# A change to a kernel

A Trainium2 kernel in Tile for eight cores. Each change is traced through the code before it is run; then its result is given, and at the end why.

## The inputs

From the reference program:

~~~python
D_MODEL = 1024
BATCH = 1
SEQ = 1024
DEPTH = 1
MLSTM_HEADS = 4
MLSTM_HEAD_DIM = D_MODEL // MLSTM_HEADS
MLSTM_WIDTH = MLSTM_HEADS * MLSTM_HEAD_DIM
MLSTM_CONV = 4
MLSTM_CHUNK = 128
ATTN_GROUPS = ((128, 1), (512, 4), (2048, 16))
ATTN_HEADS_PER_GROUP = 8
ATTN_HEAD_DIM = 64
ATTN_N_GROUPS = len(ATTN_GROUPS)
ATTN_HEADS = ATTN_N_GROUPS * ATTN_HEADS_PER_GROUP
ATTN_WIDTH = ATTN_HEADS * ATTN_HEAD_DIM
ATTN_OUT = ATTN_HEADS_PER_GROUP * ATTN_HEAD_DIM
ATTN_BLOCK = 128
N_BUCKETS = 32
MAX_DISTANCE = 2048
D_FF = -(-8 * D_MODEL // (3 * 256)) * 256
EPS = 1e-6
IN_SIZES = (MLSTM_WIDTH, MLSTM_WIDTH, MLSTM_WIDTH, 2 * MLSTM_HEADS, MLSTM_WIDTH,
            ATTN_WIDTH, ATTN_WIDTH, ATTN_WIDTH, 2 * D_MODEL)
IN_WIDTH = sum(IN_SIZES)
kernel_name = "hybrid_mlstm_dilated_swa_gated"
_drawn_inputs = setup_float32
def setup_float32(seed: int = 0) -> dict:
    key = jax.random.key(0)
    ks = jax.random.split(key, 20)
    nrm = lambda k, shape, scale: jax.random.normal(k, shape, jnp.float32) * scale
    x = jax.random.normal(ks[0], (BATCH, SEQ, D_MODEL), jnp.float32)
    norm_mix_g = 1.0 + nrm(ks[1], (DEPTH, D_MODEL), 0.02)
    w_in = nrm(ks[2], (DEPTH, D_MODEL, IN_WIDTH), D_MODEL ** -0.5)
    ig_bias = nrm(ks[3], (DEPTH, MLSTM_HEADS), 0.1)
    fg_bias = jnp.linspace(3.0, 6.0, MLSTM_HEADS, dtype=jnp.float32)[None] + nrm(ks[4], (DEPTH, MLSTM_HEADS), 0.1)
    b_gate_if = jnp.concatenate([ig_bias, fg_bias], axis=-1)
    conv_w = nrm(ks[5], (DEPTH, MLSTM_CONV, 2 * MLSTM_WIDTH), MLSTM_CONV ** -0.5)
    conv_b = nrm(ks[6], (DEPTH, 2 * MLSTM_WIDTH), 0.02)
    mlstm_norm_g = 1.0 + nrm(ks[7], (DEPTH, MLSTM_WIDTH), 0.02)
    w_proj_a = nrm(ks[8], (DEPTH, MLSTM_WIDTH, D_MODEL), MLSTM_WIDTH ** -0.5)
    w_proj_b = nrm(ks[9], (DEPTH, ATTN_OUT, D_MODEL), ATTN_OUT ** -0.5)
    w_out = nrm(ks[10], (DEPTH, D_MODEL, D_MODEL), D_MODEL ** -0.5)
    norm_ffn_g = 1.0 + nrm(ks[11], (DEPTH, D_MODEL), 0.02)
    w_gate = nrm(ks[12], (DEPTH, D_MODEL, D_FF), D_MODEL ** -0.5)
    w_up = nrm(ks[13], (DEPTH, D_MODEL, D_FF), D_MODEL ** -0.5)
    w_down = nrm(ks[14], (DEPTH, D_FF, D_MODEL), D_FF ** -0.5)
    rel_bias = nrm(ks[15], (N_BUCKETS, ATTN_HEADS), 0.5)
    norm_final_g = 1.0 + nrm(ks[16], (D_MODEL,), 0.02)
    return {"x": x, "norm_mix_g": norm_mix_g, "w_in": w_in, "b_gate_if": b_gate_if,
            "conv_w": conv_w, "conv_b": conv_b, "mlstm_norm_g": mlstm_norm_g,
            "w_proj_a": w_proj_a, "w_proj_b": w_proj_b, "w_out": w_out,
            "norm_ffn_g": norm_ffn_g, "w_gate": w_gate, "w_up": w_up, "w_down": w_down,
            "rel_bias": rel_bias, "norm_final_g": norm_final_g}
def setup_float32(seed=0):
    import zlib
    import numpy as np
    out = dict(_drawn_inputs(seed))
    spreads = {}
    factors = {'norm_mix_g': 4.859,
     'conv_b': 64.0,
     'mlstm_norm_g': 22.676,
     'norm_ffn_g': 10.653,
     'norm_final_g': 23.332}
    for name, (base, spread) in spreads.items():
        noise = np.random.default_rng([zlib.crc32(name.encode()), seed]).standard_normal(out[name].shape)
        drawn = base * np.exp(spread * noise) if base else spread * noise
        out[name] = __import__('jax').numpy.asarray(drawn.astype(out[name].dtype))
    for name, factor in factors.items():
        out[name] = (out[name] * factor).astype(out[name].dtype)
    return out
def setup_inputs():
    return {k: jnp.asarray(v).astype(jnp.bfloat16) for k, v in setup_float32(0).items()}
~~~

## The kernel

This version passes the check below. Parts that the changes do not touch are left out, as marked.

~~~python
import contextlib
import math
import ml_dtypes
import numpy as np
import concourse.bass as bass
import concourse.tile as tile
from concourse import mybir
from concourse.replica_groups import get_cc_xor_peer_info, get_hbm_peer
BF = mybir.dt.bfloat16
F32 = mybir.dt.float32
ALU = mybir.AluOpType
ACTF = mybir.ActivationFunctionType
AX = mybir.AxisListType
S = 1024
D = 1024
KT = 8
EPS = 1e-6
NEG = -30000.0
C_V = 2048
C_IF = 3072
C_O = 3080
C_QA = 4104
C_KA = 5640
C_VA = 7176
C_G = 8712
DFF = 2816
NFF = DFF // 128
GROUPS = [list(range(8))]
def input_shard_spec():
    return {}
def _bucket(n):
    n = np.asarray(n)
    nf = np.maximum(n, 1).astype(np.float32)
    large = 16 + (np.log(nf / np.float32(16)) / np.float32(math.log(2048 / 16)) * np.float32(16)).astype(np.int32)
    large = np.minimum(large, 31)
    return np.where(n < 16, n, large)
# ... lines 37 to 49 left out
def kernel(tc: tile.TileContext, ins: dict, outs: list) -> None:
    with tc.manual_schedule():
        _kernel(tc, ins, outs)
def _kernel(tc, ins, outs):
# ... lines 54 to 66 left out
    scr_f = nc.dram_tensor("scr_f", [128, 1152], BF)
    scr_v = nc.dram_tensor("scr_v", [1024, 128], BF)
# ... lines 69 to 72 left out
    def kx(ap):
        return ap.rearrange("(k p) c -> p k c", p=128)
    issued = []
    def wdma(out, in_, depth=3):
        i = nc.sync.dma_start(out=out, in_=in_)
        if len(issued) >= depth:
            tc.add_manual_dep(
                i.ins, issued[-depth].ins.name,
                mybir.DependencyInfo(mybir.DependencyClass.Sync, mybir.DependencyReason.DATA), reason="bounded queue",
            )
        issued.append(i)
    def wload(dst, src, kt, step=2, depth=3):
        for k0 in range(0, kt, step):
            k1 = min(k0 + step, kt)
            wdma(dst[:, k0:k1, :], kx(src[k0 * 128 : k1 * 128, :]), depth)
    with contextlib.ExitStack() as es:
# ... lines 89 to 91 left out
        def psg(shape, dt=F32, name="g"):
            return ps.tile(shape, dt, tag="g", bufs=5, name=name)
        idb = cpool.tile([128, 128], BF, name="idb")
        idf = cpool.tile([128, 128], F32, name="idf")
        ones128 = cpool.tile([128, 128], F32, name="ones128")
        onb = cpool.tile([128, 128], BF, name="onb")
        nhalf = cpool.tile([128, 4], F32, name="nhalf")
        cols = cpool.tile([128, 16], F32, name="cols")
        xoT = cpool.tile([128, KT, 128], BF, name="xoT")
        rG = cpool.tile([128, 2, 8, 128], BF, name="rG")
        rA = cpool.tile([128, 8, 2, 128], BF, name="rA")
        ryb = cpool.tile([64, 8, 128], BF, name="ryb")
        wb = cpool.tile([128, 4, D], BF, name="wb")
        p1 = es.enter_context(contextlib.ExitStack())
        a1 = p1.enter_context(tc.sbuf_pool(name="a1", bufs=1))
        aX = es.enter_context(tc.sbuf_pool(name="aX", bufs=1, side="right"))
        qx = aX.tile([128, 8320], BF, tag="x", name="qx")
# ... lines 109 to 112 left out
        xts = [a0.tile([128, D], BF, name=f"xt{t}") for t in range(8)]
        gr = a0.tile([16, 128], BF, name="gr")
        cpr = a0.tile([5, 384], BF, name="cpr")
        tabr = a0.tile([32, 3, 8], BF, name="tabr")
        sel = a0.tile([33, 1152], BF, name="sel")
        wA = wpool.tile([128, KT, 768], BF, tag="w", name="wA")
        wB = wpool.tile([128, KT, 834], BF, tag="w", name="wB")
        wk, watt, wq = wA[:, :, 0:128], wA[:, :, 128:512], wA[:, :, 512:768]
        wv, wva, wo, wg = wB[:, :, 0:130], wB[:, :, 130:322], wB[:, :, 322:578], wB[:, :, 578:834]
        wif = aH.tile([128, KT, 8], BF, name="wif")
        own_s = pid_s * 128
        oth_s = (pid_s // 2) * 256 + 128 - (pid_s % 2) * 128
        nc.vector.memset(onb[:], 1.0)
        nc.vector.memset(ones128[:], 1.0)
        nc.sync.dma_start(out=idb[:], in_=c_idb[:])
        dmy = cpool.tile([128, 4], F32, name="dmy")
        nc.scalar.dma_start(out=gr[0:8, :], in_=ins["norm_mix_g"][0].rearrange("(k p) -> k p", p=128))
        nc.scalar.dma_start(out=gr[8:16, :], in_=ins["norm_ffn_g"][0].rearrange("(k p) -> k p", p=128))
        for t in range(8):
            nc.sync.dma_start(out=xts[t][:], in_=x[t * 128 : (t + 1) * 128, :])
            if t == 0:
                nc.scalar.activation(dmy[:], ones128[:, 0:4], ACTF.Square)
            if t == 3:
                nc.scalar.dma_start(out=idf[:], in_=c_f32[:, 0:128])
        att_cols = ((C_KA, 0), (C_KA, 1), (C_QA, 0), (C_QA, 1), (C_QA, 2), (C_KA, 2))
        for j in (0, 1, 4, 5, 2, 3):
            base, g = att_cols[j]
            wdma(watt[:, :, 64 * j : 64 * j + 64], kx(w_in[:, bass.ds(pid_s * 64 + (base + 512 * g), 64)]))
        wdma(wk, kx(w_in[:, bass.ds(own_s + 1024, 128)]))
        nc.sync.dma_start(out=wif[:], in_=kx(w_in[:, C_IF : C_IF + 8]))
        for i, o in enumerate((own_s + 1024, own_s, oth_s)):
            nc.sync.dma_start(out=cpr[0:4, 128 * i : 128 * i + 128], in_=ins["conv_w"][0][:, bass.ds(o, 128)])
            nc.sync.dma_start(out=cpr[4:5, 128 * i : 128 * i + 128], in_=ins["conv_b"][:, bass.ds(o, 128)])
        wdma(wv[:, :, 0:128], kx(w_in[:, bass.ds(own_s + C_V, 128)]))
        nc.gpsimd.dma_start(out=tabr[:], in_=ins["rel_bias"][:, :].rearrange("b (g h) -> b g h", g=3))
        nc.gpsimd.dma_start(out=sel[:], in_=c_sel[:])
        hT = aH.tile([128, KT, S + 4], BF, name="hT")
        rb = aH.tile([128, S + 4], F32, name="rb")
        kraw = a1.tile([128, S + 4], BF, tag="kx", name="kraw")
        k_own = a1.tile([128, S], BF, name="k_own")
        k_oth = a1.tile([128, S], BF, name="k_oth")
        v_own = a1.tile([128, 8, 129], BF, name="v_own")
        v_oth = a1.tile([128, 8, 129], BF, name="v_oth")
        va = aH.tile([128, 8, 256], BF, name="va")
        va12 = aH.tile([128, 2, 8, 128], BF, name="va12")
        msgA = a1.tile([128, 8, 2, 128], BF, name="msgA")
        nc.gpsimd.memset(nhalf[:], -0.5)
        nc.gpsimd.memset(hT[:, :, 0:4], 0.0)
        nc.gpsimd.memset(rb[:, 0:4], 0.0)
        nc.gpsimd.memset(kraw[:, 0:4], 0.0)
        bias2 = aH.tile([128, 64, 2], BF, name="bias2")
        nc.gpsimd.memset(bias2[:], NEG)
        nc.gpsimd.memset(v_own[:, :, 128:129], 1.0)
        cc1 = p1.enter_context(
            tc.collective(
                replica_groups=GROUPS, shared_outs=[rG[:], rA[:], ryb[:], k_oth[:], v_oth[:]], sems=6
            )
        )
        nc.gpsimd.memset(va[:, :, 192:256], 1.0)
        nc.gpsimd.memset(msgA[:], 0.0)
        nc.gpsimd.memset(va12[:, :, :, 64:128], 1.0)
        warm = psg([128, 128], name="warm")
        for i in range(32):
            nc.tensor.matmul(warm[:], lhsT=onb[:], rhs=onb[:], start=True, stop=True)
        pgr = psg([128, 16], BF, name="pgr")
        nc.tensor.transpose(pgr[:], gr[:], idb[0:16, 0:16])
        nc.vector.tensor_copy(cols[:], pgr[:])
        ss = a1.tile([128, 8], F32, name="ss")
        rT = a1.tile([128, 8], F32, name="rT")
        def hts(k, a, n):
            return hT[:, k, 4 + a : 4 + a + n]
        def xsquare(t):
            junk = a0.tile([128, D], BF, tag="junk", bufs=1, name="junk")
            nc.scalar.activation(junk[:], xts[t][:], ACTF.Square, accum_out=ss[:, t : t + 1])
        def xquarter(qd):
            for h in range(2):
                pt = psg([128, 4, 256], BF, name="pt")
                for u in range(2):
                    for kk in range(4):
                        k = 4 * h + kk
                        nc.tensor.transpose(
                            pt[:, kk, u * 128 : (u + 1) * 128], xts[2 * qd + u][:, k * 128 : (k + 1) * 128], idb[:]
                        )
                nc.vector.tensor_tensor(
                    hT[:, 4 * h : 4 * h + 4, 4 + qd * 256 : 4 + (qd + 1) * 256], pt[:],
                    cols[:, 4 * h : 4 * h + 4].unsqueeze(2).to_broadcast([128, 4, 256]), ALU.mult,
                )
        def token_scale(n):
            s4 = slice(4 * n, 4 * n + 4)
            nc.gpsimd.tensor_scalar(rT[:, s4], ss[:, s4], 1.0 / D, EPS, ALU.mult, ALU.add)
            nc.gpsimd.tensor_tensor(rT[:, s4], rT[:, s4], nhalf[:], ALU.pow)
        def token_bcast(n):
            prb = psg([128, 512], name="prb")
            for t in range(4):
                nc.tensor.matmul(
                    prb[:, t * 128 : (t + 1) * 128], lhsT=rT[:, 4 * n + t : 4 * n + t + 1].to_broadcast([128, 128]),
                    rhs=idf[:], start=True, stop=True,
                )
            nc.scalar.copy(rb[:, 4 + 512 * n : 4 + 512 * n + 512], prb[:])
        def rbs(n):
            return rb[:, 4 + 512 * n : 516 + 512 * n]
        def kmm(n):
            pp = psg([128, 512], name="pk")
            for k in range(KT):
                nc.tensor.matmul(
                    pp[:], lhsT=wk[:, k, :], rhs=hts(k, n * 512, 512), start=(k == 0), stop=(k == KT - 1)
                )
            return pp
        def kevac(n, pp):
            nc.vector.tensor_tensor(kraw[:, 4 + n * 512 : 4 + (n + 1) * 512], pp[:], rbs(n), ALU.mult)
        def kproj(n):
            kevac(n, kmm(n))
        qA, k01 = qx[:, 4224:5248], qx[:, 5248:6272]
        qC, k2 = qx[0:64, 6272:7296], qx[0:64, 7296:8320]
        def attproj(j, n):
            sl = slice(n * 512, (n + 1) * 512)
            pp = psg([128, 512], name="patt")
            for k in range(KT):
                nc.tensor.matmul(
                    pp[:], lhsT=watt[:, k, j * 128 : (j + 1) * 128], rhs=hts(k, n * 512, 512),
                    start=(k == 0), stop=(k == KT - 1),
                )
            return pp
        def attevac(j, n, pp):
            sl = slice(n * 512, (n + 1) * 512)
            r_ = rbs(n)
            if j == 0:
                nc.vector.tensor_tensor(k01[:, sl], pp[:], r_, ALU.mult)
            elif j == 1:
                nc.vector.scalar_tensor_tensor(qA[:, sl], pp[:], 0.125, r_, ALU.mult, ALU.mult)
            else:
                nc.vector.scalar_tensor_tensor(qC[:, sl], pp[0:64, :], 0.125, r_[0:64, :], ALU.mult, ALU.mult)
                nc.vector.tensor_tensor(
                    k2.rearrange("p (b a i) -> p i b a", b=8, a=2)[:, n * 32 : (n + 1) * 32, :, :],
                    pp[64:128, :].rearrange("p (i b a) -> p i b a", b=8, a=2),
                    r_[64:128, :].rearrange("p (i b a) -> p i b a", b=8, a=2), ALU.mult,
                )
# ... lines 250 to 252 left out
        taba = a1.tile([33, 3], BF, name="taba")
# ... lines 254 to 257 left out
        fsb = a0.tile([128, 1152], BF, name="fsb")
# ... lines 259 to 273 left out
        bifs = a1.tile([128, 2], F32, name="bifs")
        bias01 = aH.tile([128, 2, 256], BF, name="bias01")
        b2tmp = aH.tile([128, 64], BF, name="b2tmp")
# ... lines 277 to 284 left out
        bif = a1.tile([128, 8], BF, name="bif")
        nc.sync.dma_start(out=bif[:], in_=ins["b_gate_if"][:, :].to_broadcast([128, 8]))
        tri = a1.tile([128, 128], F32, name="tri")
        nc.sync.dma_start(out=tri[:], in_=c_f32[:, 128:256])
        tmask = a1.tile([128, 2, 128], F32, name="tmask")
        nc.sync.dma_start(out=tmask[:].rearrange("p a b -> p (a b)"), in_=c_tm[:, bass.ds((pid_s % 2) * 256, 256)])
        gmb = a1.tile([128, 256], BF, name="gmb")
# ... lines 292 to 300 left out
        wdma(wg, kx(w_in[:, bass.ds(pid_s * 256 + C_G, 256)]))
        wload(wb, ins["w_proj_b"][0], 4)
        wa = wpool.tile([128, 8, 1024], BF, tag="w", name="wa")
        wload(wa, ins["w_proj_a"][0], 8)
        wout = wpool.tile([128, 8, 1024], BF, tag="w", name="wout")
        wload(wout, ins["w_out"][0], 8)
        def att(j, n):
            attevac(j, n, attproj(j, n))
        hq = qx[:, 0:4224].rearrange("p (k j t) -> p k j t", k=KT, j=4)
        rbq = aH.tile([128, 4, 132], F32, name="rbq")
        def halo(js):
            for j in js:
                o = (pid_g % 2) * 128 + 256 * j
                nc.gpsimd.tensor_copy(hq[:, :, j, :], hT[:, :, bass.ds(o, 132)])
                nc.gpsimd.tensor_copy(rbq[:, j, :], rb[:, bass.ds(o, 132)])
        att(0, 0)
        token_scale(1)
        att(2, 0)
        att(1, 0)
        pcv = psg([128, 3, 8], BF, name="pcv")
        ccv = a1.tile([128, 3, 8], F32, name="ccv")
        for c in range(3):
            nc.tensor.transpose(pcv[:, c, 0:5], cpr[:, c * 128 : (c + 1) * 128], idb[0:5, 0:5])
        nc.vector.tensor_copy(ccv[:, :, 0:5], pcv[:, :, 0:5])
        nc.vector.tensor_copy(wv[:, :, 128:129], wif[:, :, bass.ds(pid_v // 2, 1)])
        nc.vector.tensor_copy(wv[:, :, 129:130], wif[:, :, bass.ds(pid_v // 2 + 4, 1)])
        for a in range(2):
            nc.vector.tensor_copy(bias2[64 * a : 64 * a + 64, :, a], b2tmp[64 * a : 64 * a + 64, :])
        p0.close()
        pa3 = es.enter_context(contextlib.ExitStack())
        a3 = pa3.enter_context(tc.sbuf_pool(name="a3", bufs=1, side="right", reuse_waits="tile"))
        Sx = []
        for l, c0 in enumerate((0, 128, 0, 512, 0)):
            sx = a3.tile([128, S - c0], F32, name=f"sx{l}")
            Sx.append((sx, c0))
        mx = a3.tile([128, S], F32, tag="f4", name="mx")
        mxb = a3.tile([128, S], BF, tag="h2", name="mxb")
        am = a3.tile([128, 8], BF, name="am")
        def addbias(p, bias):
            nc.tensor.matmul(p, lhsT=idb[:], rhs=bias, start=False, stop=True, skip_group_check=True)
        def score(l, n):
            sl = slice(n * 512, (n + 1) * 512)
            p = psg([128, 512], name="pS0")
            if l == 0:
                for t in range(4):
                    ks = slice((n * 4 + t) * 128, (n * 4 + t + 1) * 128)
                    nc.tensor.matmul(
                        p[:, t * 128 : (t + 1) * 128], lhsT=k01[0:64, ks], rhs=qA[0:64, ks], start=True, stop=True
                    )
                nc.vector.tensor_tensor(
                    Sx[0][0][:, sl].rearrange("p (t i) -> p t i", t=4), p[:].rearrange("p (t i) -> p t i", t=4),
                    bias01[:, 0, 0:128].unsqueeze(1).to_broadcast([128, 4, 128]), ALU.add,
                )
            elif l == 1:
                ts = [t for t in range(4) if n * 4 + t > 0]
                for t in ts:
                    T = n * 4 + t
                    nc.tensor.matmul(
                        p[:, t * 128 : (t + 1) * 128], lhsT=k01[0:64, (T - 1) * 128 : T * 128],
                        rhs=qA[0:64, T * 128 : (T + 1) * 128], start=True, stop=True,
                    )
                f = ts[0] * 128
                nc.vector.tensor_tensor(
                    Sx[1][0][:, n * 512 + f - 128 : n * 512 + 384].rearrange("p (t i) -> p t i", i=128),
                    p[:, f:512].rearrange("p (t i) -> p t i", i=128),
                    bias01[:, 0, 128:256].unsqueeze(1).to_broadcast([128, len(ts), 128]), ALU.add,
                )
            elif l in (2, 3):
                dn_ = l - 2
                ks = slice((n - dn_) * 512, (n - dn_ + 1) * 512)
                for r in range(4):
                    nc.tensor.matmul(
                        p[:].rearrange("p (i r) -> p r i", r=4)[:, r, :],
                        lhsT=k01[64:128, ks].rearrange("p (i r) -> p r i", r=4)[:, r, :],
                        rhs=qA[64:128, sl].rearrange("p (i r) -> p r i", r=4)[:, r, :], start=True, stop=True,
                    )
                c0 = Sx[l][1]
                nc.vector.tensor_tensor(
                    Sx[l][0][:, n * 512 - c0 : (n + 1) * 512 - c0].rearrange("p (i r) -> p i r", r=4),
                    p[:].rearrange("p (i r) -> p i r", r=4),
                    bias01[:, 1, dn_ * 128 : dn_ * 128 + 128].unsqueeze(2).to_broadcast([128, 128, 4]), ALU.add,
                )
            else:
                for b in range(8):
                    nc.tensor.matmul(
                        p[:].rearrange("p (i b a) -> p b i a", b=8, a=2)[:, b, :, :],
                        lhsT=k2[:, b * 128 : (b + 1) * 128],
                        rhs=qC[:, sl].rearrange("p (i b a) -> p b i a", b=8, a=2)[:, b, :, :],
                        start=(b == 0), stop=False, skip_group_check=True,
                    )
                addbias(
                    p[:].rearrange("p (i b a) -> p i b a", b=8, a=2),
                    bias2[:, n * 32 : (n + 1) * 32, :].unsqueeze(2).to_broadcast([128, 32, 8, 2]),
                )
                nc.scalar.copy(Sx[4][0][:, sl], p[:])
        def premax(n):
            a0_, b0_ = n * 512, (n + 1) * 512
            sl = slice(a0_, b0_)
            nc.vector.tensor_tensor(mx[:, sl], Sx[0][0][:, sl], Sx[2][0][:, sl], ALU.max)
            lo = max(a0_, 128)
            nc.vector.tensor_tensor(mx[:, lo:b0_], mx[:, lo:b0_], Sx[1][0][:, lo - 128 : b0_ - 128], ALU.max)
            if n == 1:
                nc.vector.tensor_tensor(mx[:, sl], mx[:, sl], Sx[3][0][:], ALU.max)
        def lastmax(n):
            sl = slice(n * 512, (n + 1) * 512)
            nc.vector.tensor_tensor(mxb[:, sl], mx[:, sl], Sx[4][0][:, sl], ALU.max)
        def rowmax(n):
            pmx = psg([128, 4, 128], BF, name="pmx")
            for t in range(4):
                nc.tensor.transpose(pmx[:, t, :], mxb[:, (4 * n + t) * 128 : (4 * n + t + 1) * 128], idb[:])
            nc.vector.tensor_reduce(am[:, 4 * n : 4 * n + 4], pmx[:], AX.X, ALU.max)
        P = []
# ... lines 413 to 415 left out
        def softmaxrow(n):
            Ab = psg([128, 512], name="Ab")
            for t in range(4):
                nc.tensor.matmul(
                    Ab[:, t * 128 : (t + 1) * 128], lhsT=am[:, 4 * n + t : 4 * n + t + 1].to_broadcast([128, 128]),
                    rhs=idb[:], start=True, stop=True,
                )
            Abs = a3.tile([128, 512], F32, tag="abs", bufs=1, name="Abs")
            nc.scalar.copy(Abs[:], Ab[:])
            Abt[n] = (Ab, Abs)
        def softsub(n, ls, eng):
            a0_, b0_ = n * 512, (n + 1) * 512
            src = Abt[n][0] if eng is nc.vector else Abt[n][1]
            for l in ls:
                sx, c0 = Sx[l]
                lo = max(a0_, c0)
                if lo >= b0_:
                    continue
                eng.tensor_tensor(
                    sx[:, lo - c0 : b0_ - c0], sx[:, lo - c0 : b0_ - c0], src[:, lo - a0_ :], ALU.subtract
                )
        def softexp(n, ls):
            a0_, b0_ = n * 512, (n + 1) * 512
            for l in ls:
                sx, c0 = Sx[l]
                lo = max(a0_, c0)
                if lo >= b0_:
                    continue
                nc.scalar.activation(P[l][:, lo - c0 : b0_ - c0], sx[:, lo - c0 : b0_ - c0], ACTF.Exp)
        ifp = a1.tile([128, 8, 2], F32, name="ifp")
        def vproj(ts):
            for t in ts:
                pv = psg([128, 130], name="pv")
                for k in range(KT):
                    nc.tensor.matmul(pv[:], lhsT=hts(k, t * 128, 128), rhs=wv[:, k, :], start=(k == 0), stop=(k == KT - 1))
                nc.scalar.mul(v_own[:, t, 0:128], pv[:, 0:128], rT[:, t : t + 1])
                nc.scalar.mul(ifp[:, t, :], pv[:, 128:130], rT[:, t : t + 1])
        def vaproj(ts):
            for t in ts:
                pv = psg([128, 192], name="pva")
                for k in range(KT):
                    nc.tensor.matmul(pv[:], lhsT=hts(k, t * 128, 128), rhs=wva[:, k, :], start=(k == 0), stop=(k == KT - 1))
                nc.scalar.mul(va[:, t, 0:192], pv[:], rT[:, t : t + 1])
        qraw = a1.tile([128, 2, 4, 132], BF, name="qraw")
        qT = [a1.tile([128, 4, 128], BF, name=f"qT{c}") for c in range(2)]
        par_v = pid_v % 2
        pqs = {}
        def qhalf(c, jj):
            pp = psg([128, 264], name="pq")
            for k in range(KT):
                nc.tensor.matmul(
                    pp[:], lhsT=wq[:, k, c * 128 : (c + 1) * 128],
                    rhs=hq[:, k, 2 * jj : 2 * jj + 2, :].rearrange("p j t -> p (j t)"),
                    start=(k == 0), stop=(k == KT - 1),
                )
            pqs[c, jj] = pp
        def qhevac(c, jj):
            ppv = pqs[c, jj][:].rearrange("p (j t) -> p j t", j=2).unsqueeze(1)
            nc.vector.tensor_tensor(
                qraw[:, bass.ds(par_v if c == 0 else 1 - par_v, 1), 2 * jj : 2 * jj + 2, :], ppv,
                rbq[:, 2 * jj : 2 * jj + 2, :].unsqueeze(1), ALU.mult,
            )
        ybf = a1.tile([128, 4, 128], BF, name="ybf")
        ryv = ryb[:].rearrange("p (j a) c -> p a j c", a=2)
        kacc = a1.tile([128, S], F32, tag="so", name="kacc")
        ktmp = a1.tile([128, S], F32, tag="mg", name="ktmp")
        def kconv(n):
            o = 512 * n
            acc, tmp = kacc[:, o : o + 512], ktmp[:, o : o + 512]
            nc.gpsimd.tensor_scalar(acc, kraw[:, 1 + o : 513 + o], ccv[:, 0, 0:1], ccv[:, 0, 4:5], ALU.mult, ALU.add)
            for j in range(1, 4):
                nc.gpsimd.tensor_scalar(tmp, kraw[:, 1 + j + o : 513 + j + o], ccv[:, 0, j : j + 1], 0.0, ALU.mult, ALU.add)
                nc.gpsimd.tensor_tensor(acc, acc, tmp, ALU.add)
        qacc = a3.tile([128, 2, 4, 128], F32, tag="f4", name="qacc")
        def qconv(js):
            w = ccv[:, 1, :]
            for j in js:
                if j == 0:
                    nc.vector.tensor_scalar(qacc[:, 0], qraw[:, 0, :, 1:129], w[:, 0:1], w[:, 4:5], ALU.mult, ALU.add)
                else:
                    nc.vector.scalar_tensor_tensor(
                        qacc[:, 0], qraw[:, 0, :, 1 + j : 129 + j], w[:, j : j + 1], qacc[:, 0], ALU.mult, ALU.add
                    )
        ktv = ktmp[:].rearrange("p (c j t) -> p c j t", c=2, j=4)
        def qconv_pool():
            w = ccv[:, 2, :]
            nc.gpsimd.tensor_scalar(qacc[:, 1], qraw[:, 1, :, 1:129], w[:, 0:1], w[:, 4:5], ALU.mult, ALU.add)
            for j in range(1, 4):
                nc.gpsimd.tensor_scalar(ktv[:, 1], qraw[:, 1, :, 1 + j : 129 + j], w[:, j : j + 1], 0.0, ALU.mult, ALU.add)
                nc.gpsimd.tensor_tensor(qacc[:, 1], qacc[:, 1], ktv[:, 1], ALU.add)
        def qtanh(c):
            nc.scalar.activation(ktv[:, c], qacc[:, c], ACTF.Tanh, scale=0.5)
        def qsilu(c):
            nc.vector.scalar_tensor_tensor(qT[c][:], ktv[:, c], 1.0, qacc[:, c], ALU.add, ALU.mult)
        def own(src, name):
            o = a1.tile([128, 4], F32, name=name)
            nc.vector.tensor_copy(
                o[:].unsqueeze(2), src[:].rearrange("q (j p) -> q j p", p=2)[:, :, bass.ds(pid_v % 2, 1)]
            )
            return o
        def a2a(i, dst, src):
            return cc1.remote_dma_broadcast_einops(dst, src, remote_sem=cc1.sems[i], rearrange="R P S F -> S P R F")
        Mb = ps.tile([128, 512], F32, tag="mb", bufs=1, name="Mb")
        Ws = []
        Mds = []
        def wmask(j0):
            Md = a1.tile([128, 2, 128], F32, tag="Md", bufs=4, name="Md")
            nc.vector.tensor_tensor(
                Md[:], Mb[:, j0 * 128 : (j0 + 1) * 128].unsqueeze(1).to_broadcast([128, 2, 128]), tmask[:], ALU.add
            )
            Mds.append(Md)
        def wexp(j0):
            n = (4 - j0) * 128
            for i in (2 * j0, 2 * j0 + 1):
                W = a1.tile([128, n], BF, name=f"W{i}")
                nc.scalar.activation(W[:, 0:128], Mds[j0][:, i % 2, :], ACTF.Exp, bias=av[:, i : i + 1], scale=-1.0)
                if n > 128:
                    nc.scalar.activation(W[:, 128:n], Mb[:, (j0 + 1) * 128 :], ACTF.Exp, bias=av[:, i : i + 1], scale=-1.0)
                Ws.append(W)
        def wblock(i):
            j0 = i // 2
            n = (4 - j0) * 128
            pS = psg([128, 512], name="pSm")
            for c in range(2):
                nc.tensor.matmul(
                    pS[:, 0:n], lhsT=(k_own, k_oth)[c][:, i * 128 : (i + 1) * 128],
                    rhs=qT[c][:, j0:4, :].rearrange("p j t -> p (j t)"), start=(c == 0), stop=(c == 1),
                )
            nc.vector.scalar_tensor_tensor(Ws[i][:], pS[:, 0:n], 1.0 / 64, Ws[i][:], ALU.mult, ALU.mult)
        gu = []
        wd = []
        def load_gu(c, pool, **kw):
            n = 512 if c < 5 else 256
            t_ = pool.tile([128, 8, 2, n], BF, name=f"gu{c}", **kw)
            d = 4 if c < 3 else 5
            wload(t_[:, :, 0, :], ins["w_gate"][0][:, c * 512 : c * 512 + n], 8, depth=d)
            wload(t_[:, :, 1, :], ins["w_up"][0][:, c * 512 : c * 512 + n], 8, depth=d)
            gu.append(t_)
        halo((0, 1))
        token_bcast(1)
        kproj(0)
        kconv(0)
        score(0, 0)
        score(1, 0)
        score(2, 0)
        premax(0)
        vproj(range(0, 4))
        halo((2, 3))
        rTo = own(rT, "rTo")
        nc.vector.tensor_scalar(rTo[:], rTo[:], 0.5, None, ALU.mult)
        nc.vector.tensor_scalar(gmb[:], gmb[:], 0.5, None, ALU.mult)
        nc.vector.tensor_copy(bifs[:, 0:1], bif[:, bass.ds(pid_v // 2, 1)])
        nc.vector.tensor_copy(bifs[:, 1:2], bif[:, bass.ds(pid_v // 2 + 4, 1)])
        att(2, 1)
        vproj((4, 5))
        score(4, 0)
        lastmax(0)
        vproj((6, 7))
        rowmax(0)
        ig = a1.tile([128, 8], F32, name="ig")
        fg = a1.tile([128, 8], F32, name="fg")
        fe = a1.tile([128, 8], F32, name="fe")
        nc.vector.tensor_scalar(fg[:], ifp[:, :, 1], bifs[:, 1:2], None, ALU.add)
        nc.vector.tensor_scalar(ig[:], ifp[:, :, 0], bifs[:, 0:1], None, ALU.add)
        nc.scalar.activation(fe[:], fg[:], ACTF.Abs)
        nc.scalar.activation(fe[:], fe[:], ACTF.Exp, scale=-1.0)
        nc.scalar.activation(fe[:], fe[:], ACTF.Ln, bias=1.0)
        pk1 = kmm(1)
        softmaxrow(0)
        softsub(0, (0, 1), nc.vector)
        lf = a1.tile([128, 8], F32, name="lf")
        nc.vector.scalar_tensor_tensor(lf[:], fg[:], 0.0, fe[:], ALU.min, ALU.subtract)
        kevac(1, pk1)
        kconv(1)
        pB = psg([128, 16], name="pB")
        nc.tensor.matmul(pB[:, 0:8], lhsT=tri[:], rhs=lf[:], start=True, stop=True)
        nc.tensor.matmul(pB[:, 8:16], lhsT=ones128[:], rhs=lf[:], start=True, stop=True)
        pp01 = attproj(0, 1)
        tot = a1.tile([128, 8], F32, name="tot")
        nc.vector.tensor_copy(tot[:], pB[:, 8:16])
        carry = a1.tile([128, 8], F32, name="carry")
        nc.vector.memset(carry[:, 0:1], 0.0)
        nc.vector.tensor_tensor_scan(carry[:, 1:8], ones128[:, 0:7], tot[:, 0:7], 0.0, ALU.mult, ALU.add)
        Bt = a1.tile([128, 8], F32, name="Bt")
        nc.vector.tensor_tensor(Bt[:], pB[:, 0:8], carry[:], ALU.add)
        av = a1.tile([128, 8], F32, name="av")
        nc.vector.tensor_tensor(av[:], ig[:], Bt[:], ALU.subtract)
        softsub(0, (2, 4), nc.vector)
        attevac(0, 1, pp01)
        softexp(0, (0, 1, 2, 4))
        paT = psg([8, 128], name="paT")
        nc.tensor.transpose(paT[:], av[:], idf[:])
        pp11 = attproj(1, 1)
        aT = a1.tile([8, 128], F32, name="aT")
        nc.vector.tensor_copy(aT[:], paT[:])
        cm = a1.tile([8, 128], F32, name="cm")
        nc.vector.tensor_tensor_scan(cm[:], ones128[0:8, :], aT[:], -1e30, ALU.mult, ALU.max)
        attevac(1, 1, pp11)
        pt1 = psg([1, 8], name="pt1")
        nc.tensor.transpose(pt1[:], cm[:, 127:128], idf[0:8, 0:8])
        qhalf(0, 0)
        tm = a1.tile([1, 8], F32, name="tm")
        nc.vector.memset(tm[:], 0.0)
        nc.vector.tensor_copy(tm[:, 1:8], pt1[:, 0:7])
        tmc = a1.tile([1, 8], F32, name="tmc")
        nc.vector.tensor_tensor_scan(tmc[:], ones128[0:1, 0:8], tm[:], 0.0, ALU.mult, ALU.max)
        qhevac(0, 0)
        pt2 = psg([8, 1], name="pt2")
        nc.tensor.transpose(pt2[:], tmc[:], idf[0:1, 0:1])
        qhalf(0, 1)
        pm = a1.tile([8, 1], F32, name="pm")
        nc.vector.tensor_copy(pm[:], pt2[:])
        Mrow = a1.tile([8, 128], F32, name="Mrow")
        nc.vector.tensor_scalar(Mrow[:], cm[:], pm[:], 0.0, ALU.max, ALU.max)
        qhevac(0, 1)
        pM = psg([128, 8], name="pM")
        nc.tensor.transpose(pM[:], Mrow[:], idf[0:8, 0:8])
        score(4, 1)
        score(0, 1)
        Mt = a1.tile([128, 8], F32, name="Mt")
        nc.vector.tensor_copy(Mt[:], pM[:])
        Mo = own(Mt, "Mo")
        em = a1.tile([128, 8], F32, name="em")
        nc.vector.tensor_tensor(em[:], Bt[:], Mt[:], ALU.add)
        score(1, 1)
        for j in range(4):
            nc.tensor.matmul(
                Mb[:, j * 128 : (j + 1) * 128], lhsT=Mo[:, j : j + 1].to_broadcast([128, 128]), rhs=idf[:],
                start=True, stop=True,
            )
        nc.scalar.activation(ktmp[:], kacc[:], ACTF.Tanh, scale=0.5)
        score(2, 1)
        qhalf(1, 0)
        qhevac(1, 0)
        qhalf(1, 1)
        score(3, 1)
        qhevac(1, 1)
        nc.vector.scalar_tensor_tensor(k_own[:], ktmp[:], 1.0, kacc[:], ALU.add, ALU.mult)
        for arm in tc.SwitchCoreId([mybir.EngineType.Pool], n=128):
            nbr = get_hbm_peer(arm.pa)
            assert nbr.peer_dma_mask.bit_count() == 16
            for i, (dst, src) in enumerate(((k_oth[:], k_own[:]), (v_oth[:], v_own[:]))):
                cc1.remote_dma(
                    dst, src, remote_sem=cc1.sems[3 + i], pid=nbr.peer_pid, routing_id=nbr.peer_routing_id,
                    dma_engine_mask=nbr.peer_dma_mask,
                )
        qconv_pool()
        xown = a1.tile([128, S + 4], BF, tag="kx", name="xown")
        nc.gpsimd.dma_start(out=xown[:, 0:D], in_=x[bass.ds(pid_g * 128, 128), :])
        load_gu(0, wpool, tag="w")
        premax(1)
        lastmax(1)
        nc.scalar.activation(em[:], em[:], ACTF.Exp, scale=-1.0)
        emo = own(em, "emo")
        vaproj((0, 1))
        for j0 in range(2):
            wmask(j0)
        wexp(0)
        vaproj((2, 3))
        rowmax(1)
        wexp(1)
        vaproj([4])
        softmaxrow(1)
        softsub(1, (3, 4), nc.gpsimd)
        softsub(1, (0, 1, 2), nc.vector)
        vaproj((5, 6, 7))
        qconv((0, 1, 2, 3))
        softexp(1, (0, 1, 2))
        qtanh(1)
        qsilu(1)
        qtanh(0)
        qsilu(0)
        for j0 in range(2, 4):
            wmask(j0)
        nc.sync.dma_start(out=scr_v[:].rearrange("(t p) c -> p t c", p=128), in_=va[:, :, 0:128])
        for n in range(2):
            nc.sync.dma_start(
                out=va12[:, 0, :, 0:64].rearrange("p (r n) c -> p r n c", n=2)[:, :, n, :],
                in_=bass.AP(scr_v, 512 * 128 * n, [[512, 128], [128, 4], [1, 64]]),
            )
        for a in range(2):
            nc.sync.dma_start(
                out=va12[64 * a : 64 * a + 64, 1, :, 0:64],
                in_=bass.AP(scr_v, 128 * a + 64, [[16 * 128, 64], [256, 8], [1, 64]]),
            )
        so = a1.tile([128, 4, 256], F32, tag="so", name="so")
        def oproj(j):
            po = psg([128, 256], name="po")
            for k in range(KT):
                nc.tensor.matmul(po[:], lhsT=hq[:, k, j, 4:132], rhs=wo[:, k, :], start=(k == 0), stop=(k == KT - 1))
            nc.scalar.activation(so[:, j, :], po[:], ACTF.Tanh, scale=rTo[:, j : j + 1])
            nc.gpsimd.tensor_tensor(so[:, j, :], so[:, j, :], gmb[:], ALU.mult)
            nc.gpsimd.tensor_tensor(so[:, j, :], so[:, j, :], gmb[:], ALU.add)
        msgG = a1.tile([128, 2, 8, 128], BF, tag="mg", name="msgG")
        def gproj(i, n):
            pp = psg([128, 512], name="pg")
            for k in range(KT):
                nc.tensor.matmul(
                    pp[:], lhsT=wg[:, k, i * 128 : (i + 1) * 128], rhs=hts(k, n * 512, 512),
                    start=(k == 0), stop=(k == KT - 1),
                )
            nc.vector.scalar_tensor_tensor(pp[:], pp[:], 0.5, rbs(n), ALU.mult, ALU.mult)
            nc.scalar.activation(
                msgG[:, i, 4 * n : 4 * n + 4, :], pp[:].rearrange("p (t c) -> p t c", t=4), ACTF.Tanh
            )
        yas = {}
        def hblock(j):
            pN = psg([128, 257], name="pN")
            for vs, c0, c1 in ((v_own, 128, 257), (v_oth, 0, 128)):
                for i in range(2 * j + 2):
                    o = (j - i // 2) * 128
                    nc.tensor.matmul(
                        pN[:, c0:c1], lhsT=Ws[i][:, o : o + 128], rhs=vs[:, i, 0 : c1 - c0], start=(i == 0), stop=(i == 2 * j + 1)
                    )
            st = a1.tile([128, 6], F32, tag="bst", bufs=2, name="bst")
            mv = a1.tile([128, 2], F32, tag="bmv", bufs=2, name="bmv")
            dn = a1.tile([128, 1], F32, tag="dn", bufs=2, name="dn")
            rs = a1.tile([128, 1], F32, tag="rs", bufs=2, name="rs")
            nc.vector.scalar_tensor_tensor(dn[:], pN[:, 256:257], -1.0, emo[:, j : j + 1], ALU.mult, ALU.max)
            nc.vector.bn_stats(st[:], pN[:, 0:256])
            nc.vector.tensor_tensor(dn[:], pN[:, 256:257], dn[:], ALU.max)
            nc.vector.bn_aggr(mv[:], st[:])
            nc.vector.reciprocal(dn[:], dn[:])
            nc.vector.scalar_tensor_tensor(rs[:], mv[:, 1:2], dn[:], dn[:], ALU.mult, ALU.mult)
            nc.vector.tensor_scalar(rs[:], rs[:], EPS, None, ALU.add)
            t1 = a1.tile([128, 256], F32, tag="t1", bufs=2, name="t1")
            nc.vector.scalar_tensor_tensor(t1[:], pN[:, 0:256], mv[:, 0:1], so[:, j, :], ALU.subtract, ALU.mult)
            nc.gpsimd.tensor_tensor(rs[:], rs[:], nhalf[:, 0:1], ALU.pow)
            nc.gpsimd.tensor_tensor(rs[:], rs[:], dn[:], ALU.mult)
            ya = a1.tile([128, 256], BF, tag="ya", bufs=2, name="ya")
            nc.scalar.mul(ya[:], t1[:], rs[:])
            yas[j] = ya
        def hsend(j):
            pt = psg([128, 2, 128], BF, name="pya")
            for c in range(2):
                nc.tensor.transpose(pt[:, c, :], yas[j][:, c * 128 : (c + 1) * 128], idb[:])
            nc.vector.tensor_copy(
                msgA[:, 2 * j : 2 * j + 2, :, :].rearrange("p s c t -> p s (c t)")[:, bass.ds(pid_v % 2, 1), :],
                pt[:].rearrange("p c t -> p (c t)").unsqueeze(1),
            )
        O = ps.tile([128, S], F32, tag="o", bufs=1, name="O")
        def attout0():
            for T in range(8):
                nc.tensor.matmul(
                    O[:, T * 128 : (T + 1) * 128], lhsT=va[:, T, 128:256], rhs=P[0][:, T * 128 : (T + 1) * 128],
                    start=(T % 4 == 0), stop=False, skip_group_check=True,
                )
            for T in range(1, 8):
                nc.tensor.matmul(
                    O[:, T * 128 : (T + 1) * 128], lhsT=va[:, T - 1, 128:256], rhs=P[1][:, (T - 1) * 128 : T * 128],
                    start=False, stop=False, skip_group_check=True,
                )
        ybT = a3.tile([64, 8, 128], BF, name="ybT")
        def attout(n):
            sl = slice(n * 512, (n + 1) * 512)
            ov = O[:, sl].rearrange("p (i r) -> p r i", r=4)
            for r in range(4):
                nc.tensor.matmul(
                    ov[:, r, :], lhsT=va12[:, 0, 2 * r + n, :], rhs=P[2][:, sl].rearrange("p (i r) -> p r i", r=4)[:, r, :],
                    start=False, stop=False, skip_group_check=True,
                )
                if n == 1:
                    nc.tensor.matmul(
                        ov[:, r, :], lhsT=va12[:, 0, 2 * r, :], rhs=P[3].rearrange("p (i r) -> p r i", r=4)[:, r, :],
                        start=False, stop=False, skip_group_check=True,
                    )
            for b in range(8):
                nc.tensor.matmul(
                    O[:, sl].rearrange("p (i b a) -> p b i a", b=8, a=2)[:, b, :, :], lhsT=va12[:, 1, b, :],
                    rhs=P[4][:, sl].rearrange("p (i b a) -> p b i a", b=8, a=2)[:, b, :, :],
                    start=False, stop=(b == 7), skip_group_check=True,
                )
        rl = a3.tile([64, S], F32, tag="f4", name="rl")
        def attln():
            for n in range(2):
                nc.scalar.activation(rl[:, n * 512 : (n + 1) * 512], O[64:128, n * 512 : (n + 1) * 512], ACTF.Ln)
            for n in range(2):
                sl = slice(n * 512, (n + 1) * 512)
                nc.scalar.activation(rl[:, sl], rl[:, sl], ACTF.Exp, scale=-1.0)
        def attmul():
            for n in range(2):
                sl = slice(n * 512, (n + 1) * 512)
                nc.vector.tensor_tensor(
                    ybT[:, 4 * n : 4 * n + 4, :].rearrange("p t c -> p (t c)"), O[0:64, sl], rl[:, sl], ALU.mult
                )
        cc1.wait_inc(cc1.sems[3], 16, acquire=[k_oth[:]])
        cc1.wait_inc(cc1.sems[4], 16, acquire=[v_oth[:]])
        oproj(0)
        oproj(1)
        softexp(1, (3, 4))
        oproj(2)
        oproj(3)
        load_gu(1, aX, tag="x")
        wexp(2)
        wblock(0)
        wblock(1)
        wexp(3)
        wblock(2)
        wblock(3)
        attout0()
        wblock(4)
        wblock(5)
        wblock(6)
        wblock(7)
        hblock(0)
        attout(0)
        attout(1)
        hblock(1)
        attln()
        gproj(0, 0)
        hblock(2)
        hsend(0)
        attmul()
        inc_yb = a2a(2, ryb[:], ybT[:])
        gproj(0, 1)
        hblock(3)
        hsend(1)
        inc_g0 = a2a(0, rG[:, 0], msgG[:, 0])
        gproj(1, 0)
        hsend(2)
        hsend(3)
        inc_ya = a2a(1, rA[:].rearrange("p s a c -> p s (a c)"), msgA[:].rearrange("p s a c -> p s (a c)"))
        gproj(1, 1)
        inc_g1 = a2a(5, rG[:, 1], msgG[:, 1])
        pxo = psg([128, 8, 128], BF, name="pxo")
        for k in range(8):
            nc.tensor.transpose(pxo[:, k, :], xown[:, k * 128 : (k + 1) * 128], idb[:])
        nc.scalar.copy(xoT[:], pxo[:])
        cc1.wait_inc(cc1.sems[2], inc_yb, acquire=[ryb[:]])
        nc.vector.tensor_copy(ybf[0:64, :, :], ryv[:, 0, :, :])
        nc.vector.tensor_copy(ybf[64:128, :, :], ryv[:, 1, :, :])
        pbs = []
        for i in range(2):
            pb = psg([128, 4, 128], name="pb")
            for j in range(4):
                c = i * 4 + j
                for k in range(4):
                    nc.tensor.matmul(
                        pb[:, j, :], lhsT=wb[:, k, c * 128 : (c + 1) * 128], rhs=ybf[:, k, :], start=(k == 0), stop=(k == 3)
                    )
            pbs.append(pb)
        cc1.wait_inc(cc1.sems[1], inc_ya, acquire=[rA[:]])
        cc1.wait_inc(cc1.sems[0], inc_g0, acquire=[rG[:, 0]])
        cc1.wait_inc(cc1.sems[5], inc_g1, acquire=[rG[:, 1]])
        nc.scalar.activation(dmy[:], nhalf[:], ACTF.Silu)
        pa3.close()
        pH.close()
        p1.close()
        aw = es.enter_context(tc.sbuf_pool(name="aw", bufs=1, side="right", reuse_waits="tile"))
        a2 = es.enter_context(tc.sbuf_pool(name="a2", bufs=1, reuse_waits="tile"))
        every = [a2.tile([128, 8, 256], BF, name=f"every{i}") for i in range(4)]
        gfb = aw.tile([128, D], BF, name="gfb")
# ... lines 868 to 870 left out
        for c in range(3):
            n = 8 if c < 2 else 6
            t_ = wpool.tile([128, n, 1024], BF, tag="w", name=f"wd{c}")
# ... lines 874 to 881 left out
        yaT = a2.tile([128, 4, 256], BF, name="yaT")
        yaV = yaT[:].rearrange("p h (c t) -> p (h c) t", c=2)
        mT = a2.tile([128, 8, 128], BF, name="mT")
# ... lines 885 to 894 left out
        for i in range(2):
            pb = pbs[i]
            tb = a2.tile([128, 4, 128], F32, tag="tb", bufs=2, name="tb")
            for u in range(2):
                nc.vector.scalar_tensor_tensor(
                    tb[:, u::2, :], rGv[:, 4 + 2 * i : 6 + 2 * i, u, :], 1.0, pb[:, u::2, :], ALU.add, ALU.mult
                )
            tbs.append(tb)
        for i in range(4):
# ... lines 904 to 910 left out
            ta = a2.tile([128, 2, 128], F32, tag="ta", bufs=2, name="ta")
            nc.vector.scalar_tensor_tensor(ta[:], rGv[:, i, :, :], 1.0, pa[:], ALU.add, ALU.mult)
            nc.vector.tensor_tensor(
                mT[:, 2 * i : 2 * i + 2, :], ta[:], tbs[i // 2][:, 2 * (i % 2) : 2 * (i % 2) + 2, :], ALU.add
            )
        x1T = a2.tile([128, 8, 128], F32, tag="x1T", name="x1T")
        hfT = a2.tile([128, 8, 128], BF, name="hfT")
        sq = a2.tile([128, 8, 128], BF, name="sq")
        for i in range(4):
# ... lines 920 to 927 left out
            s2 = slice(2 * i, 2 * i + 2)
            nc.vector.scalar_tensor_tensor(x1T[:, s2, :], px[:], 0.5, xoT[:, s2, :], ALU.mult, ALU.add)
            nc.vector.tensor_tensor(
                hfT[:, s2, :], x1T[:, s2, :], cols[:, 8 + 2 * i : 10 + 2 * i].unsqueeze(2).to_broadcast([128, 2, 128]), ALU.mult
            )
            nc.scalar.activation(sq[:, s2, :], x1T[:, s2, :], ACTF.Square)
        rbm = a2.tile([128, 128], F32, name="rbm")
        rtk = a2.tile([128, 1], F32, name="rtk")
        x1 = a2.tile([128, D], F32, name="x1")
        acts = []
        pd0 = ps.tile([128, 512], F32, tag="mb", bufs=1, name="pd0")
        pd1 = ps.tile([128, D], F32, tag="o", bufs=1, name="pd1")
        pd = (pd0[:], pd1[:, 0:512])
        def ffn(c):
# ... lines 942 to 944 left out
            for dst, u in ((pga, 0), (pup, 1)):
# ... lines 946 to 951 left out
                if c == 0 and u == 0:
                    pss = psg([128, 1], name="pss")
                    for k in range(8):
                        nc.tensor.matmul(pss[:], lhsT=sq[:, k, :], rhs=onb[:, 0:1], start=(k == 0), stop=(k == 7))
                    nc.vector.tensor_scalar(rtk[:], pss[:], 1.0 / D, EPS, ALU.mult, ALU.add)
                    nc.gpsimd.tensor_tensor(rtk[:], rtk[:], nhalf[:, 0:1], ALU.pow)
            if c == 0:
# ... lines 959 to 961 left out
            z = a2.tile([128, 4, 128], F32, tag="z", bufs=2, name="z")
# ... lines 963 to 965 left out
            sg = a2.tile([128, 4, 128], F32, tag="sg", bufs=2, name="sg")
            nc.scalar.activation(sg[:, 0:nj, :], z[:, 0:nj, :], ACTF.Silu)
            act = a2.tile([128, 4, 128], BF, name=f"act{c}")
            nc.vector.tensor_tensor(act[:, 0:nj, :], sg[:, 0:nj, :], pup[:, 0:nj, :], ALU.mult)
            acts.append(act)
        def down(fs, n):
            for f in fs:
                nc.tensor.matmul(
                    pd[n], lhsT=acts[f // 4][:, f % 4, :],
                    rhs=wd[f // 8][:, f % 8, n * 512 : (n + 1) * 512],
                    start=(f == 0), stop=(f == NFF - 1), skip_group_check=True,
                )
# ... lines 978 to 987 left out
        x2 = a2.tile([128, D], F32, tag="x1T", name="x2")
        ss3 = a2.tile([128, 2], F32, name="ss3")
        junk2 = a2.tile([128, 512], BF, name="junk2")
        r3 = a2.tile([128, 1], F32, name="r3")
        cc2.wait_entry_barrier(synchronizes=[e[:] for e in every])
        for n in range(2):
            down(range(16, NFF), n)
            sl = slice(n * 512, (n + 1) * 512)
            nc.vector.scalar_tensor_tensor(x2[:, sl], pd[n], rtk[:], x1[:, sl], ALU.mult, ALU.add)
            nc.scalar.activation(junk2[:], x2[:, sl], ACTF.Square, accum_out=ss3[:, n : n + 1])
            if n == 0:
                nc.vector.tensor_scalar(r3[:], ss3[:, 0:1], 1.0 / D, EPS, ALU.mult, ALU.add)
        nc.vector.scalar_tensor_tensor(r3[:], ss3[:, 1:2], 1.0 / D, r3[:], ALU.mult, ALU.add)
        nc.gpsimd.tensor_tensor(r3[:], r3[:], nhalf[:, 0:1], ALU.pow)
        for i in range(4):
# ... lines 1003 to 1026 left out
~~~

## The check

Each version is built for the chip and then run in the instruction-level simulator with its race detector on. The run must end, and the outputs must be finite and agree with the reference within bounds. A version can fail by a data race, a semaphore race, a deadlock, NaN or inf, wrong values, a read of memory that it has not written, or a refusal by the build. The simulator fills memory that was never written with NaN and refuses most reads of bytes that still belong to an earlier tile. Tile gives a tile its slot at its first write; tiles of one tag take their slots in the order in which the code first writes them, while other ready work may be reordered; a deadlock over slots is found when the kernel is built.

## Change 1, to the kernel above

~~~diff
--- before.py
+++ after.py
@@ -155,7 +155,6 @@
         v_oth = a1.tile([128, 8, 129], BF, name="v_oth")
         va = aH.tile([128, 8, 256], BF, name="va")
         va12 = aH.tile([128, 2, 8, 128], BF, name="va12")
-        msgA = a1.tile([128, 8, 2, 128], BF, name="msgA")
         nc.gpsimd.memset(nhalf[:], -0.5)
         nc.gpsimd.memset(hT[:, :, 0:4], 0.0)
         nc.gpsimd.memset(rb[:, 0:4], 0.0)
@@ -169,7 +168,6 @@
             )
         )
         nc.gpsimd.memset(va[:, :, 192:256], 1.0)
-        nc.gpsimd.memset(msgA[:], 0.0)
         nc.gpsimd.memset(va12[:, :, :, 64:128], 1.0)
         warm = psg([128, 128], name="warm")
         for i in range(32):
@@ -333,7 +331,7 @@
         for l, c0 in enumerate((0, 128, 0, 512, 0)):
             sx = a3.tile([128, S - c0], F32, name=f"sx{l}")
             Sx.append((sx, c0))
-        mx = a3.tile([128, S], F32, tag="f4", name="mx")
+        mx = a1.tile([128, S], F32, tag="ms", name="mx")
         mxb = a3.tile([128, S], BF, tag="h2", name="mxb")
         am = a3.tile([128, 8], BF, name="am")
         def addbias(p, bias):
@@ -581,10 +579,9 @@
         nc.scalar.activation(fe[:], fe[:], ACTF.Exp, scale=-1.0)
         nc.scalar.activation(fe[:], fe[:], ACTF.Ln, bias=1.0)
         pk1 = kmm(1)
-        softmaxrow(0)
-        softsub(0, (0, 1), nc.vector)
         lf = a1.tile([128, 8], F32, name="lf")
         nc.vector.scalar_tensor_tensor(lf[:], fg[:], 0.0, fe[:], ALU.min, ALU.subtract)
+        softmaxrow(0)
         kevac(1, pk1)
         kconv(1)
         pB = psg([128, 16], name="pB")
@@ -600,9 +597,9 @@
         nc.vector.tensor_tensor(Bt[:], pB[:, 0:8], carry[:], ALU.add)
         av = a1.tile([128, 8], F32, name="av")
         nc.vector.tensor_tensor(av[:], ig[:], Bt[:], ALU.subtract)
-        softsub(0, (2, 4), nc.vector)
+        softsub(0, (0, 1), nc.vector)
         attevac(0, 1, pp01)
-        softexp(0, (0, 1, 2, 4))
+        softexp(0, (0, 1))
         paT = psg([8, 128], name="paT")
         nc.tensor.transpose(paT[:], av[:], idf[:])
         pp11 = attproj(1, 1)
@@ -611,8 +608,10 @@
         cm = a1.tile([8, 128], F32, name="cm")
         nc.vector.tensor_tensor_scan(cm[:], ones128[0:8, :], aT[:], -1e30, ALU.mult, ALU.max)
         attevac(1, 1, pp11)
+        softsub(0, (2, 4), nc.vector)
         pt1 = psg([1, 8], name="pt1")
         nc.tensor.transpose(pt1[:], cm[:, 127:128], idf[0:8, 0:8])
+        softexp(0, (2, 4))
         qhalf(0, 0)
         tm = a1.tile([1, 8], F32, name="tm")
         nc.vector.memset(tm[:], 0.0)
@@ -644,13 +643,15 @@
                 start=True, stop=True,
             )
         nc.scalar.activation(ktmp[:], kacc[:], ACTF.Tanh, scale=0.5)
+        nc.vector.scalar_tensor_tensor(k_own[:], ktmp[:], 1.0, kacc[:], ALU.add, ALU.mult)
         score(2, 1)
+        score(3, 1)
+        for j0 in range(2):
+            wmask(j0)
         qhalf(1, 0)
         qhevac(1, 0)
         qhalf(1, 1)
-        score(3, 1)
         qhevac(1, 1)
-        nc.vector.scalar_tensor_tensor(k_own[:], ktmp[:], 1.0, kacc[:], ALU.add, ALU.mult)
         for arm in tc.SwitchCoreId([mybir.EngineType.Pool], n=128):
             nbr = get_hbm_peer(arm.pa)
             assert nbr.peer_dma_mask.bit_count() == 16
@@ -665,28 +666,33 @@
         load_gu(0, wpool, tag="w")
         premax(1)
         lastmax(1)
+        msgA = a1.tile([128, 8, 2, 128], BF, tag="ms", name="msgA")
         nc.scalar.activation(em[:], em[:], ACTF.Exp, scale=-1.0)
         emo = own(em, "emo")
-        vaproj((0, 1))
-        for j0 in range(2):
+        vaproj((0,))
+        wexp(0)
+        vaproj((1,))
+        for j0 in range(2, 4):
             wmask(j0)
-        wexp(0)
-        vaproj((2, 3))
+        vaproj((2,))
+        wexp(1)
+        vaproj((3,))
         rowmax(1)
-        wexp(1)
         vaproj([4])
+        qconv((0, 1))
         softmaxrow(1)
+        softsub(1, (0, 1, 2), nc.vector)
+        wexp(2)
         softsub(1, (3, 4), nc.gpsimd)
-        softsub(1, (0, 1, 2), nc.vector)
+        nc.gpsimd.memset(msgA[:, :, :, :], 0.0)
         vaproj((5, 6, 7))
-        qconv((0, 1, 2, 3))
+        qconv((2, 3))
         softexp(1, (0, 1, 2))
+        qtanh(0)
+        qsilu(0)
         qtanh(1)
         qsilu(1)
-        qtanh(0)
-        qsilu(0)
-        for j0 in range(2, 4):
-            wmask(j0)
+        wexp(3)
         nc.sync.dma_start(out=scr_v[:].rearrange("(t p) c -> p t c", p=128), in_=va[:, :, 0:128])
         for n in range(2):
             nc.sync.dma_start(
@@ -806,26 +812,24 @@
         oproj(2)
         oproj(3)
         load_gu(1, aX, tag="x")
-        wexp(2)
         wblock(0)
         wblock(1)
-        wexp(3)
+        attout0()
         wblock(2)
         wblock(3)
-        attout0()
+        attout(0)
+        attout(1)
+        attln()
         wblock(4)
         wblock(5)
         wblock(6)
         wblock(7)
         hblock(0)
-        attout(0)
-        attout(1)
         hblock(1)
-        attln()
         gproj(0, 0)
         hblock(2)
+        attmul()
         hsend(0)
-        attmul()
         inc_yb = a2a(2, ryb[:], ybT[:])
         gproj(0, 1)
         hblock(3)
~~~

### Trace

1. Hunks in order.
 - `msgA` loses its early a1 tile and its early Pool memset.
 - `mx` moves from a3 tag "f4" to a1 tag "ms".
 - `softmaxrow(0)` moves below `lf`, both `softsub(0, ...)` calls move later, and `softexp(0, ...)` is split, its (2, 4) part moved later. These touch PSUM tag "g", Sx and P.
 - The `k_own` product moves up, `score(3,1)` moves up, and `wmask(0)`, `wmask(1)` move up (Mb, Md, tmask).
 - `msgA` is created again in a1 tag "ms" after `lastmax(1)`. Its memset now follows the Pool `softsub(1, (3, 4))`.
 - `wmask(2)`, `wmask(3)` and all `wexp` calls move up. `qconv` is split, `qtanh(0)` goes before `qtanh(1)`, and the vector softsub goes before the Pool one.
 - `attout0`, `attout`, `attln` and `attmul` move up among `wblock` and `hblock`.

2. Space. `mx` is 1024 x 4 = 4096 bytes per partition; `msgA` is 8 x 2 x 128 x 2 = 4096 bytes. Tag "ms" holds 4096, exactly what `msgA` alone took in a1. In a3, tag "f4" keeps `qacc` (2 x 4 x 128 x 4 = 4096) and `rl` (4096). Neither pool grows.

3. Does the shared "ms" slot form a cycle or leave a stale user? First writes: `mx` at `premax(0)`, `msgA` at `nc.gpsimd.memset(msgA[:, :, :, :], 0.0)`. The last access of `mx` is the read in `lastmax(1)`: `nc.vector.tensor_tensor(mxb[:, sl], mx[:, sl], Sx[4][0][:, sl], ALU.max)`. `rowmax` reads only `mxb`. That Vector read stands ahead of the Pool memset and needs only scores 0 to 4 of n=1, whose PE and ACT parts stand earlier. The memset waits backwards only.

4. Are all bytes of `msgA` written before the send? The memset covers all 4096 bytes. `hsend(j)` then writes slots 2j and 2j+1, at parity `pid_v % 2`, for j = 0, 1, 2, 3. The other parity stays 0. The first `hsend` comes after `hblock(2)`, well below the memset, and write-after-write between Pool and Vector is tracked on the same tile. Each byte sent is either zero or payload, as before.

5. Tag "f4" now goes `qacc`, `rl`. `qacc` is first written by `qconv_pool()`, with no predecessor to wait for. `rl` is first written in `attln`, and the last `qacc` reads are `qsilu(0)` and `qsilu(1)`, both above it in the code. Moving `attln` to before `wblock(4)` keeps that order.

6. PSUM tag "g", five slots, where `Ab` of n=0 lives longer. First writes run pk1, Ab, pB, pp01, paT, pp11, pt1. pp11 is the sixth and can take pk1's slot, freed by `kevac(1, pk1)` above it. Live at pp11 are Ab, pp11 and at most pB, pp01, paT, whose readers (`tot`, `Bt`, `attevac(0,1)`, `aT`) are on Vector. Does `aT` sit behind something that needs pp11? `aT` is before `attevac(1, 1, pp11)`. The last Ab read, `softsub(0, (2, 4), nc.vector)`, precedes pt1 in the code, so even a strict rotation giving pt1 Ab's slot waits on an earlier instruction.

7. Scores against the late softsub. `softsub(0, (2,4))` changes Sx[2] and Sx[4] columns 0 to 511 and `softexp(0, (2,4))` reads them. `score(4,1)` writes columns 512 to 1023, after both. For l=3, lo = 512 and b0_ = 512, so n=0 skips it, as it was never in the list. All of l = 0, 1, 2, 4 are still subtracted and exponentiated once for n=0, and 0 to 4 once for n=1. The definitions of P are not printed; the first write through P[3] stays at `softexp(1, (3, 4))`, after `rowmax(1)` read `mxb`, and P[0], P[1], P[2], P[4] stay in that order.

8. `k_own` early. It reads `ktmp` after `nc.scalar.activation(ktmp[:], kacc[:], ...Tanh...)` directly above. That waits for `kconv(1)` on Pool, which needs `kevac(1, pk1)`, much earlier on Vector. `qconv_pool` and `qtanh` overwrite `ktv`, which is `ktmp`, only afterwards. The remote send of `k_own` also stays after it.

9. Masks. `wmask(0)` reads Mb after the four matmuls that fill it. `Md` has bufs=4 and exactly four tiles are made, so no slot is reused. `Mds` is appended 0, 1, 2, 3. `wexp(j0)` is called 0, 1, 2, 3, so `Ws` holds W0 to W7 in index order, and `wexp(3)`, with n = 128, skips its second activation. `wexp(2)` is called after `wmask(2)` and `wexp(3)` after `wmask(3)`. ACT in `wexp(0)` and Vector in `wmask(2)` both read the Mb bank; the Trainium skill's PSUM page counts even read against read as a collision. Tile serializes any two engines in one bank within a tensor, which orders them, and the order follows the code with no back edge.

10. q path. `qconv((0, 1))` starts `qacc[:, 0]` with j = 0 and adds tap 1; `qconv((2, 3))` adds taps 2 and 3, then `qtanh(0)`. `qraw` is complete after `qhevac(1, 1)`. c=0 and c=1 use disjoint halves of `ktv`, so swapping them changes no value.

11. Softmax n=1. `softmaxrow(1)` writes Ab and Abs. Vector reads Ab for 0, 1, 2, and Pool reads the SBUF copy Abs for 3, 4, so GpSimd stays off PSUM. The single "abs" slot's earlier tile has no reader beyond its own write. `softexp(1, (3, 4))` still comes later, after `oproj(1)`.

12. Attention output moved up. `attout0` needs P[0], P[1]; `attout(0)` and `attout(1)` need P[2], P[3], P[4] and va12. Each is written above, the va12 DMAs included. In O, starts occur at T = 0 and 4 only, clearing the has_written bits of banks 0 and 1 once each; later matmuls run with start=False, overwriting where the bit is clear and accumulating where it is set. The interleaved `wblock` matmuls go to "g" banks, so has_written of O is not cleared. `attln` reads O[64:128] only after the last b = 7 matmul of each bank. `attmul` follows `attln` and precedes `inc_yb`.

13. Collective waits are untouched: sems[3] and sems[4] are acquired before any `wblock` or `hblock`, so k_oth and v_oth reads stay behind them. No wait or increment was removed.

14. Weighing: no step leaves a fault. The riskiest new access is the Pool memset of `msgA` over `mx`'s slot; it closes on `lastmax(1)` being the last reader and standing earlier in the code. Residual risk lies in the unprinted P definitions. The forecast is a pass.

Verdict before the run: it passes the check (chance of passing: 90 in 100).

### Result

The version passed the check.

## Why change 1 passed

A near version read memory that it had not written, or went out of bounds:

~~~text
concourse.bass_interp.WorkerFailure: Worker process crashed during simulation: 1 (exit code 1), 2 (exit code 1), 3 (exit code 1), 4 (exit code 1), 7 (exit code 1), 8 (exit code 1)
Worker 1 raised RuntimeError: Attempt to read data for sbuf tensor msgA_1100 (id: 106) accessed memory that's potentially conflicting with
- mx_450 (line 334, id: 72)
(The other workers' errors are in this exception's `raised`, and on stderr.)
~~~

From that version to this one:

~~~diff
--- before.py
+++ after.py
@@ -685,4 +685,5 @@
         wexp(2)
         softsub(1, (3, 4), nc.gpsimd)
+        nc.gpsimd.memset(msgA[:, :, :, :], 0.0)
         vaproj((5, 6, 7))
         qconv((2, 3))
~~~

`msgA` now follows `mx` in a1 tag "ms", and both are 4096 bytes per partition. The easiest place to break is the half of `msgA` that carries no payload. In `hsend(j)`, `[:, bass.ds(pid_v % 2, 1), :]` indexes the `s` axis of `msgA[:, 2 * j : 2 * j + 2, :, :]`. So each call fills one slot, 2j + parity, of 512 bytes. Four calls fill 2048 bytes, while the `inc_ya` send reads all 4096.

The other 2048 bytes come only from `nc.gpsimd.memset(msgA[:, :, :, :], 0.0)`. The near version lacks exactly that line. There the copies in `hsend` are the tile's only writes, and the send still reads bytes last written through `mx`. The message names this reading tile and earlier owner: `msgA_1100` against `mx_450`. The simulator's rule on bytes of an earlier tile decides the near case.

The memset also cannot come too early. Tile gives `msgA` its slot at that first write, and the last use of `mx`, the read in `lastmax(1)`, stands earlier in the code and depends on nothing from `msgA`. The first `hsend` comes after `hblock(2)`, so the zeros precede the payload, and Tile orders the Pool and Vector writes to the same tile.

On a chip. No chip run of this version is shown, and a pass in the simulator leaves that open.

The trace in hindsight. The forecast was right. Steps 3 and 4 decided it: slot handover after `lastmax(1)`, then a full memset before the send.

Step 4 is false in "writes slots 2j and 2j+1, at parity `pid_v % 2`". The parity picks the slot, so one call writes only slot 2j + parity, both `c` entries. Four of eight slots get payload and four stay zero. The conclusion survives, because the memset covers all 4096 bytes.

The end of step 7, on P, rested on left-out definitions. The pass settles for this check that the order of first writes there, the PSUM slot use of step 6 and the earlier `attln` of step 5 do no harm.

To carry over. When a message buffer moves into a slot used before by another tile, count the bytes its payload writes fill against the bytes the send reads, and where the payload falls short, check that an initialisation covers the rest before the send, here a full one after the old tile's last read and before the first payload write.
